# S5 rotation tables: doubling build on the scalar and vector engines, staged through DRAM in both layers, with a new generator in the mixing phase

A Trainium2 kernel in Tile, reviewed for correctness before it was run.

## The reference

~~~python
import math
import jax
import jax.numpy as jnp
from jax import lax
import numpy as np
D_MODEL = 1024
BATCH = 1
SEQ = 512
DEPTH = 2
CHUNK = 64
N_BRANCH = 4
BRANCH_WIDTH = D_MODEL // N_BRANCH
RET_HEADS = 4
RET_DV = BRANCH_WIDTH // RET_HEADS
RET_DK = RET_DV // 2
ATT_HEADS = 4
ATT_DH = BRANCH_WIDTH // ATT_HEADS
ATT_LEFT_CHUNKS = 8
ATT_MAX_REL = 128
GLA_HEADS = 4
GLA_DV = BRANCH_WIDTH // GLA_HEADS
GLA_DK = GLA_DV // 2
GLA_GATE_RANK = 16
GLA_GATE_TAU = 16.0
S5_GROUP = 16
S5_GROUPS = BRANCH_WIDTH // S5_GROUP
S5_STATE = 64
D_FF = ((8 * D_MODEL // 3 + 255) // 256) * 256
DEEPNORM_ALPHA = (2.0 * DEPTH) ** 0.25
DEEPNORM_BETA = (8.0 * DEPTH) ** -0.25
LN_EPS = 1e-5
IN_SIZES = (
    RET_HEADS * RET_DK, RET_HEADS * RET_DK, RET_HEADS * RET_DV, RET_HEADS * RET_DV,
    ATT_HEADS * ATT_DH, ATT_HEADS * ATT_DH, ATT_HEADS * ATT_DH,
    GLA_HEADS * GLA_DK, GLA_HEADS * GLA_DK, GLA_HEADS * GLA_DV, GLA_HEADS * GLA_DV,
    GLA_GATE_RANK,
    BRANCH_WIDTH,
)
IN_WIDTH = sum(IN_SIZES)
kernel_name = "hybrid_gated_streaming_encoder"
def _split_cols(h, sizes):
    out, start = [], 0
    for s in sizes:
        out.append(h[..., start:start + s])
        start += s
    return out
def _layer_norm(x, g, b):
    xf = x.astype(jnp.float32)
    mu = jnp.mean(xf, axis=-1, keepdims=True)
    var = jnp.mean(jnp.square(xf - mu), axis=-1, keepdims=True)
    y = (xf - mu) * lax.rsqrt(var + LN_EPS) * g.astype(jnp.float32) + b.astype(jnp.float32)
    return y.astype(x.dtype)
def _head_norm(o):
    mu = jnp.mean(o, axis=-1, keepdims=True)
    var = jnp.mean(jnp.square(o - mu), axis=-1, keepdims=True)
    return (o - mu) * lax.rsqrt(var + LN_EPS)
def _rotary(x, pos):
    half = x.shape[-1] // 2
    inv = 1.0 / (10000.0 ** (jnp.arange(half, dtype=jnp.float32) / half))
    ang = pos.astype(jnp.float32)[:, None] * inv[None, :]
    cos = jnp.cos(ang)[None, :, None, :]
    sin = jnp.sin(ang)[None, :, None, :]
    x1, x2 = x[..., :half], x[..., half:]
    return jnp.concatenate([x1 * cos - x2 * sin, x1 * sin + x2 * cos], axis=-1)
def _retention(q, k, v, g):
    bsz, seq = q.shape[:2]
    nc = seq // CHUNK
    pos = jnp.arange(seq)
    qf = _rotary(q.astype(jnp.float32).reshape(bsz, seq, RET_HEADS, RET_DK), pos)
    kf = _rotary(k.astype(jnp.float32).reshape(bsz, seq, RET_HEADS, RET_DK), pos) * RET_DK ** -0.5
    vf = v.astype(jnp.float32)
    log_g = jnp.log(1.0 - 2.0 ** (-5.0 - jnp.arange(RET_HEADS, dtype=jnp.float32)))
    j = jnp.arange(CHUNK, dtype=jnp.float32)
    d_intra = jnp.exp(log_g[:, None, None] * jnp.abs(j[:, None] - j[None, :]))
    xi = jnp.exp(log_g[None, :] * (j[:, None] + 1.0))
    zeta = jnp.exp(log_g[None, :] * (CHUNK - 1.0 - j[:, None]))
    decay_chunk = jnp.exp(log_g * CHUNK)
    qc = qf.reshape(bsz, nc, CHUNK, RET_HEADS, RET_DK)
    kc = kf.reshape(bsz, nc, CHUNK, RET_HEADS, RET_DK)
    vc = vf.reshape(bsz, nc, CHUNK, RET_HEADS, RET_DV)
    s = jnp.einsum('bnqhd,bnkhd->bnhqk', qc, kc) * d_intra
    o_intra = jnp.einsum('bnhqk,bnkhe->bnqhe', s, vc)
    upd = jnp.einsum('bnkhd,bnkhe->bnhde', kc * zeta[None, None, :, :, None], vc)
    def step(state, u):
        return decay_chunk[None, :, None, None] * state + u, state
    init = jnp.zeros((bsz, RET_HEADS, RET_DK, RET_DV), jnp.float32)
    _, r_prev = lax.scan(step, init, jnp.moveaxis(upd, 1, 0))
    r_prev = jnp.moveaxis(r_prev, 0, 1)
    o_cross = jnp.einsum('bnqhd,bnhde->bnqhe', qc * xi[None, None, :, :, None], r_prev)
    o = _head_norm(o_intra + o_cross).reshape(bsz, seq, RET_HEADS * RET_DV)
    return (jax.nn.silu(g.astype(jnp.float32)) * o).astype(q.dtype)
def _chunk_attention(q, k, v, rel_bias):
    bsz, seq = q.shape[:2]
    nc = seq // CHUNK
    left = ATT_LEFT_CHUNKS * CHUNK
    band = left + CHUNK
    qf = q.astype(jnp.float32).reshape(bsz, seq, ATT_HEADS, ATT_DH) * ATT_DH ** -0.5
    kp = jnp.pad(k.astype(jnp.float32).reshape(bsz, seq, ATT_HEADS, ATT_DH), ((0, 0), (left, 0), (0, 0), (0, 0)))
    vp = jnp.pad(v.astype(jnp.float32).reshape(bsz, seq, ATT_HEADS, ATT_DH), ((0, 0), (left, 0), (0, 0), (0, 0)))
    jq = jnp.arange(CHUNK)[:, None]
    pk = jnp.arange(band)[None, :]
    rel = jnp.clip(left + jq - pk, -ATT_MAX_REL, ATT_MAX_REL) + ATT_MAX_REL
    bias = rel_bias.astype(jnp.float32)[:, rel]
    def one_chunk(i):
        start = i * CHUNK
        qi = lax.dynamic_slice_in_dim(qf, start, CHUNK, axis=1)
        ki = lax.dynamic_slice_in_dim(kp, start, band, axis=1)
        vi = lax.dynamic_slice_in_dim(vp, start, band, axis=1)
        s = jnp.einsum('bqhd,bkhd->bhqk', qi, ki) + bias[None]
        valid = (start - left + jnp.arange(band)) >= 0
        s = jnp.where(valid[None, None, None, :], s, -1e30)
        p = jax.nn.softmax(s, axis=-1)
        return jnp.einsum('bhqk,bkhd->bqhd', p, vi)
    o = lax.map(one_chunk, jnp.arange(nc))
    return jnp.moveaxis(o, 0, 1).reshape(bsz, seq, ATT_HEADS * ATT_DH).astype(q.dtype)
def _gla(q, k, v, r, a_lr, w_a_up, b_a):
    bsz, seq = q.shape[:2]
    nc = seq // CHUNK
    shp_k = (bsz, nc, CHUNK, GLA_HEADS, GLA_DK)
    qc = q.astype(jnp.float32).reshape(shp_k) * GLA_DK ** -0.5
    kc = k.astype(jnp.float32).reshape(shp_k)
    vc = v.astype(jnp.float32).reshape(bsz, nc, CHUNK, GLA_HEADS, GLA_DV)
    z = a_lr.astype(jnp.float32) @ w_a_up.astype(jnp.float32) + b_a.astype(jnp.float32)
    log_a = (jax.nn.log_sigmoid(z) / GLA_GATE_TAU).reshape(shp_k)
    cum = jnp.cumsum(log_a, axis=2)
    last = cum[:, :, -1:]
    k_dec = kc * jnp.exp(last - cum)
    upd = jnp.einsum('bnchk,bnchv->bnhkv', k_dec, vc)
    g_chunk = jnp.exp(last[:, :, 0])
    def combine(a, b):
        ga, ua = a
        gb, ub = b
        return ga * gb, gb[..., None] * ua + ub
    _, states = lax.associative_scan(combine, (g_chunk, upd), axis=1)
    o = jnp.einsum('bnchk,bnhkv->bnchv', qc, states)
    o = _head_norm(o).reshape(bsz, seq, GLA_HEADS * GLA_DV)
    return (jax.nn.silu(r.astype(jnp.float32)) * o).astype(q.dtype)
def _s5(u, lam_re, lam_im, log_dt, b_re, b_im, c_re, c_im, d_skip, w_glu, b_glu):
    bsz, seq = u.shape[:2]
    f32 = jnp.float32
    uf = u.astype(f32).reshape(bsz, seq, S5_GROUPS, S5_GROUP)
    lr, li = lam_re.astype(f32), lam_im.astype(f32)
    dt = jnp.exp(log_dt.astype(f32))[:, None]
    mag = jnp.exp(lr * dt)
    ab_re, ab_im = mag * jnp.cos(li * dt), mag * jnp.sin(li * dt)
    den = lr * lr + li * li
    nr, ni = ab_re - 1.0, ab_im
    coef_re = (nr * lr + ni * li) / den
    coef_im = (ni * lr - nr * li) / den
    br, bi = b_re.astype(f32), b_im.astype(f32)
    bb_re = coef_re[..., None] * br - coef_im[..., None] * bi
    bb_im = coef_re[..., None] * bi + coef_im[..., None] * br
    bu_re = jnp.einsum('bsgi,gpi->bsgp', uf, bb_re)
    bu_im = jnp.einsum('bsgi,gpi->bsgp', uf, bb_im)
    a_re = jnp.broadcast_to(ab_re, bu_re.shape)
    a_im = jnp.broadcast_to(ab_im, bu_im.shape)
    def combine(e1, e2):
        a1r, a1i, b1r, b1i = e1
        a2r, a2i, b2r, b2i = e2
        return (a2r * a1r - a2i * a1i, a2r * a1i + a2i * a1r,
                a2r * b1r - a2i * b1i + b2r, a2r * b1i + a2i * b1r + b2i)
    _, _, xr, xim = lax.associative_scan(combine, (a_re, a_im, bu_re, bu_im), axis=1)
    y = jnp.einsum('gip,bsgp->bsgi', c_re.astype(f32), xr) - jnp.einsum('gip,bsgp->bsgi', c_im.astype(f32), xim)
    y = y.reshape(bsz, seq, BRANCH_WIDTH) + d_skip.astype(f32) * uf.reshape(bsz, seq, BRANCH_WIDTH)
    y = jax.nn.gelu(y)
    y = y * jax.nn.sigmoid(y @ w_glu.astype(f32) + b_glu.astype(f32))
    return y.astype(u.dtype)
def setup_inputs(seed: int = 0) -> dict:
    key = jax.random.key(seed)
    ks = jax.random.split(key, 28)
    f32 = jnp.float32
    def nrm(k, shape, scale):
        return jax.random.normal(k, shape, f32) * scale
    n_idx = jnp.arange(S5_STATE, dtype=f32)
    gp = (DEPTH, S5_GROUPS, S5_STATE)
    return {
        'x': nrm(ks[0], (BATCH, SEQ, D_MODEL), 1.0),
        'w_in': nrm(ks[1], (DEPTH, D_MODEL, IN_WIDTH), D_MODEL ** -0.5),
        'gla_w_a': nrm(ks[2], (DEPTH, GLA_GATE_RANK, GLA_HEADS * GLA_DK), GLA_GATE_RANK ** -0.5),
        'gla_b_a': nrm(ks[3], (DEPTH, GLA_HEADS * GLA_DK), 0.1),
        'att_rel_bias': nrm(ks[4], (DEPTH, ATT_HEADS, 2 * ATT_MAX_REL + 1), 0.1),
        's5_lambda_re': -0.5 + nrm(ks[5], gp, 0.01),
        's5_lambda_im': math.pi * n_idx + nrm(ks[6], gp, 0.01),
        's5_log_dt': jax.random.uniform(ks[7], (DEPTH, S5_GROUPS), f32, math.log(1e-3), math.log(1e-1)),
        's5_b_re': nrm(ks[8], (DEPTH, S5_GROUPS, S5_STATE, S5_GROUP), (2.0 * S5_GROUP) ** -0.5),
        's5_b_im': nrm(ks[9], (DEPTH, S5_GROUPS, S5_STATE, S5_GROUP), (2.0 * S5_GROUP) ** -0.5),
        's5_c_re': nrm(ks[10], (DEPTH, S5_GROUPS, S5_GROUP, S5_STATE), S5_STATE ** -0.5),
        's5_c_im': nrm(ks[11], (DEPTH, S5_GROUPS, S5_GROUP, S5_STATE), S5_STATE ** -0.5),
        's5_d': nrm(ks[12], (DEPTH, BRANCH_WIDTH), 1.0),
        's5_w_glu': nrm(ks[13], (DEPTH, BRANCH_WIDTH, BRANCH_WIDTH), BRANCH_WIDTH ** -0.5),
        's5_b_glu': nrm(ks[14], (DEPTH, BRANCH_WIDTH), 0.02),
        'w_gate': nrm(ks[15], (DEPTH, N_BRANCH, D_MODEL, D_MODEL), D_MODEL ** -0.5),
        'b_gate': nrm(ks[16], (DEPTH, N_BRANCH, D_MODEL), 0.02),
        'w_branch': nrm(ks[17], (DEPTH, N_BRANCH, BRANCH_WIDTH, D_MODEL), BRANCH_WIDTH ** -0.5),
        'w_out': nrm(ks[18], (DEPTH, D_MODEL, D_MODEL), D_MODEL ** -0.5 * DEEPNORM_BETA),
        'ln1_g': 1.0 + nrm(ks[19], (DEPTH, D_MODEL), 0.02),
        'ln1_b': nrm(ks[20], (DEPTH, D_MODEL), 0.02),
        'w_ffn_gate': nrm(ks[21], (DEPTH, D_MODEL, D_FF), D_MODEL ** -0.5),
        'w_ffn_up': nrm(ks[22], (DEPTH, D_MODEL, D_FF), D_MODEL ** -0.5),
        'w_ffn_down': nrm(ks[23], (DEPTH, D_FF, D_MODEL), D_FF ** -0.5 * DEEPNORM_BETA),
        'ln2_g': 1.0 + nrm(ks[24], (DEPTH, D_MODEL), 0.02),
        'ln2_b': nrm(ks[25], (DEPTH, D_MODEL), 0.02),
    }
def reference(x, w_in, gla_w_a, gla_b_a, att_rel_bias, s5_lambda_re, s5_lambda_im, s5_log_dt,
              s5_b_re, s5_b_im, s5_c_re, s5_c_im, s5_d, s5_w_glu, s5_b_glu, w_gate, b_gate,
              w_branch, w_out, ln1_g, ln1_b, w_ffn_gate, w_ffn_up, w_ffn_down, ln2_g, ln2_b):
    bsz, seq = x.shape[:2]
    for l in range(DEPTH):
        h = x @ w_in[l]
        (rq, rk, rv, rg, aq, ak, av, gq, gk, gv, gr, ga, su) = _split_cols(h, IN_SIZES)
        o_ret = _retention(rq, rk, rv, rg)
        o_att = _chunk_attention(aq, ak, av, att_rel_bias[l])
        o_gla = _gla(gq, gk, gv, gr, ga, gla_w_a[l], gla_b_a[l])
        o_s5 = _s5(su, s5_lambda_re[l], s5_lambda_im[l], s5_log_dt[l], s5_b_re[l], s5_b_im[l],
                   s5_c_re[l], s5_c_im[l], s5_d[l], s5_w_glu[l], s5_b_glu[l])
        branches = (o_ret, o_att, o_gla, o_s5)
        mixed = jax.nn.sigmoid(x @ w_gate[l, 0] + b_gate[l, 0]) * (branches[0] @ w_branch[l, 0])
        for bi in range(1, N_BRANCH):
            gate = jax.nn.sigmoid(x @ w_gate[l, bi] + b_gate[l, bi])
            mixed = mixed + gate * (branches[bi] @ w_branch[l, bi])
        x = _layer_norm(DEEPNORM_ALPHA * x + mixed @ w_out[l], ln1_g[l], ln1_b[l])
        ffn = (jax.nn.silu(x @ w_ffn_gate[l]) * (x @ w_ffn_up[l])) @ w_ffn_down[l]
        x = _layer_norm(DEEPNORM_ALPHA * x + ffn, ln2_g[l], ln2_b[l])
    return x
_drawn_inputs = setup_inputs
def setup_inputs(seed=0):
    import zlib
    import numpy as np
    out = dict(_drawn_inputs(seed))
    spreads = {}
    factors = {'gla_w_a': 3.202,
     'gla_b_a': 7.936,
     'att_rel_bias': 8.0,
     's5_lambda_re': 64.0,
     's5_lambda_im': 55.776,
     's5_log_dt': 57.304,
     's5_b_re': 64.0,
     's5_b_im': 64.0,
     's5_c_re': 64.0,
     's5_c_im': 64.0,
     's5_b_glu': 64.0,
     'b_gate': 27.719}
    for name, (base, spread) in spreads.items():
        noise = np.random.default_rng([zlib.crc32(name.encode()), seed]).standard_normal(out[name].shape)
        drawn = base * np.exp(spread * noise) if base else spread * noise
        out[name] = jnp.asarray(drawn.astype(out[name].dtype))
    for name, factor in factors.items():
        out[name] = (out[name] * factor).astype(out[name].dtype)
    return out
~~~

## The kernel before

This version passed the check below.

Parts that the change does not touch are left out, as marked.

~~~python
import math
from contextlib import ExitStack
import numpy as np
import concourse.bass as bass
import concourse.tile as tile
from concourse import mybir
from concourse._compat import with_exitstack
F32 = mybir.dt.float32
F32R = mybir.dt.float32r
AF = mybir.ActivationFunctionType
ALU = mybir.AluOpType
AX = mybir.AxisListType
P = 128
S = 512
D = 1024
L = 2
NB = 4
CH = 64
NF = 22
DFF = NF * P
ALPHA = (2.0 * L) ** 0.25
EPS = 1e-5
TWO_PI = 2.0 * math.pi
MAGIC = 12582912.0
C_ID, C_PERM, C_M, C_MASK, C_IND, C_HALF = 0, 128, 256, 384, 640, 642
C_N = 644
S_BG, S_D, S_BGLU, S_LR, S_LI, S_LDT, S_FAR = 0, 32, 34, 36, 44, 52, 60
S_LN = 64
S_N = 96
BUFS = {"a": 53, "sg": 7, "acc": 8}
LAG = 1
CAP = 7
SPARE = 3.0
HOP = 0.15
LOAD = 5.0
# ... lines 36 to 80 left out
class Metered:
    def __init__(self, pace, key, eng):
        self.pace, self.key, self.eng = pace, key, eng
    def __getattr__(self, name):
        fn = getattr(self.eng, name)
        def call(out, *a, **kw):
            ins = [x for x in (*a, *kw.values()) if isinstance(x, bass.AP)]
            r = fn(out, *a, **kw)
            self.pace.issue(self.key, name, out, ins)
            return r
        return call
def bc(ap, shape):
    return ap.broadcast_to(shape)
@with_exitstack
def trunk_kernel(ctx: ExitStack, tc: tile.TileContext, xn, xt, wt, w2, wbr, wo, wgu, wdn,
                 cst, rot, dtab, par, nbias, wa, sb, sc, wglu, lng, lnb, out):
    nc = tc.nc
    pace = Pace()
    V, G, A, T, SP = (Metered(pace, *x) for x in (
        ("V", nc.vector), ("G", nc.gpsimd), ("A", nc.scalar), ("T", nc.tensor), ("SP", nc.sync)))
    def pool(name, bufs, **kw):
        return ctx.enter_context(tc.tile_pool(name=name, bufs=bufs, **kw))
# ... lines 103 to 113 left out
    def slot(s, dt=F32, tag="a"):
        n = nm(s)
        return ap_.tile([P, 512], dt, tag=tag, name=n, bufs=BUFS[tag])
    def mm_ps(s):
        n = nm(s)
        x = psm.tile([P, 512], F32, tag="mm", name=n)
        pace.ring("mm", 3, x)
        return x
    def mx_ps(s):
        n = nm(s)
        x = psx.tile([P, 512], F32, tag="mx", name=n)
        pace.ring("mx", 5, x)
        return x
    def split(h, l, src):
        A.copy(h, src)
        V.tensor_tensor(l, src, h.bitcast(F32), ALU.subtract)
    def split_slots(s, src, tags=("a", "a")):
        h, l = slot(s + "h", F32R, tags[0]), slot(s + "l", F32R, tags[1])
# ... lines 132 to 136 left out
    XH = cp.tile([P, 8, S], F32R, name="XH")
    XL = cp.tile([P, 8, S], F32R, name="XL")
    def load_x(k):
        r = slot("xr")
        SP.dma_start(r, xt[:, k, :])
        with tc.high_priority():
            split(XH[:, k, :], XL[:, k, :], r)
    ct = cp.tile([P, C_N], F32, name="ct")
    pt = cp.tile([P, L, S_N], F32, name="pt")
# ... lines 146 to 151 left out
    hb = cp.tile([P, L, 36], F32, name="hb")
    def s5_constants(l):
        NJ = 8
        def tt(o, a, b, op):
            V.tensor_tensor(o, a, b, op)
        def t8(s):
            return sm.tile([P, NJ], F32, tag=s, name=nm(s))
        mag, cfr, cfi = t8("mag"), t8("cfr"), t8("cfi")
        dt, ld, th = t8("dt"), t8("ld"), t8("th")
        lr, li = pt[:, l, S_LR:S_LR + 8], pt[:, l, S_LI:S_LI + 8]
        A.activation(dt, pt[:, l, S_LDT:S_LDT + 8], AF.Exp)
        tt(ld, lr, dt, ALU.mult)
        tt(th, li, dt, ALU.mult)
        A.activation(mag, ld, AF.Exp)
        n9 = 9 * NJ
        w = slot("s5w")
        thk, kf, kh, sn, t1, pr, pi = (w[:, n9 * i:n9 * i + n9] for i in range(7))
        for k in range(9):
            V.tensor_scalar(thk[:, NJ * k:NJ * k + NJ], th, float(2 ** k), None, ALU.mult)
        V.tensor_scalar(kf, thk, 1.0 / TWO_PI, None, ALU.mult)
        V.tensor_scalar(kf, kf, MAGIC, None, ALU.add)
        V.tensor_scalar(kf, kf, -MAGIC, None, ALU.add)
        V.tensor_scalar(kh, kf, MAGIC * 4096.0, None, ALU.add)
        V.tensor_scalar(kh, kh, -MAGIC * 4096.0, None, ALU.add)
        tt(kf, kf, kh, ALU.subtract)
        c1 = 6.28125
        c2 = float(np.float32(np.round((TWO_PI - c1) * 2 ** 21) / 2 ** 21))
        c3 = float(np.float32(TWO_PI - c1 - c2))
        for c in (c1, c2, c3):
            for kk in (kh, kf):
                V.scalar_tensor_tensor(thk, kk, -c, thk, ALU.mult, ALU.add)
        V.tensor_scalar(thk, thk, 3.1415925, -3.1415925, ALU.min, ALU.max)
        A.activation(pi, thk, AF.Sin)
        A.activation(sn, thk, AF.Sin, scale=0.5)
        tt(t1, sn, sn, ALU.mult)
        V.tensor_scalar(pr, t1, -2.0, 1.0, ALU.mult, ALU.add)
        nr, ni, den = t8("nr"), t8("ni"), t8("den")
        a1 = t1[:, 0:NJ]
        tt(nr, mag, pr[:, 0:NJ], ALU.mult)
        V.tensor_scalar(nr, nr, -1.0, None, ALU.add)
        tt(ni, mag, pi[:, 0:NJ], ALU.mult)
        tt(den, lr, lr, ALU.mult)
        tt(a1, li, li, ALU.mult)
        tt(den, den, a1, ALU.add)
        V.reciprocal(den, den)
        tt(cfr, nr, lr, ALU.mult)
        tt(a1, ni, li, ALU.mult)
        tt(cfr, cfr, a1, ALU.add)
        tt(cfr, cfr, den, ALU.mult)
        tt(cfi, ni, lr, ALU.mult)
        tt(a1, nr, li, ALU.mult)
        tt(cfi, cfi, a1, ALU.subtract)
        tt(cfi, cfi, den, ALU.mult)
        eb, ea = slot("eb"), slot("ea")
        vb = lambda a, i, n: a[:, NJ * n * i:NJ * n * (i + 1)].rearrange("p (j n) -> p j n", n=n)
        tabs = [vb(ea, 0, 16), vb(ea, 1, 16), vb(eb, 0, 32), vb(eb, 1, 32)]
        for (er, ei, k0, lv) in ((*tabs[2:4], 0, 5), (*tabs[0:2], 5, 4)):
            G.memset(er[:, :, 0:1], 1.0)
            G.memset(ei[:, :, 0:1], 0.0)
            for k in range(lv):
                n = 2 ** k
                sh = [P, NJ, n]
                c = bc(pr[:, NJ * (k0 + k):NJ * (k0 + k + 1)].unsqueeze(2), sh)
                s = bc(pi[:, NJ * (k0 + k):NJ * (k0 + k + 1)].unsqueeze(2), sh)
                uu = ea[:, 256:256 + NJ * n].rearrange("p (j n) -> p j n", n=n)
                G.tensor_tensor(uu, ei[:, :, 0:n], s, ALU.mult)
                G.tensor_tensor(er[:, :, n:2 * n], er[:, :, 0:n], c, ALU.mult)
                G.tensor_tensor(er[:, :, n:2 * n], er[:, :, n:2 * n], uu, ALU.subtract)
                G.tensor_tensor(uu, ei[:, :, 0:n], c, ALU.mult)
                G.tensor_tensor(ei[:, :, n:2 * n], er[:, :, 0:n], s, ALU.mult)
                G.tensor_tensor(ei[:, :, n:2 * n], ei[:, :, n:2 * n], uu, ALU.add)
        return mag, cfr, cfi, tabs
    esp = dr.tile([8, 2, P, 512], F32, name="esp")
    def s5_table(j, tabs):
        v3 = lambda a: a.rearrange("p (a b) -> p a b", b=32)
        s3 = [P, 16, 32]
        er, ei, tm, tn = slot("er"), slot("ei"), slot("et"), slot("et")
        ar, ai = (bc(x[:, j, :].unsqueeze(2), s3) for x in tabs[0:2])
        br_, bi_ = (bc(x[:, j:j + 1, :], s3) for x in tabs[2:4])
        G.tensor_tensor(v3(er), ar, br_, ALU.mult)
        G.tensor_tensor(v3(tm), ai, bi_, ALU.mult)
        G.tensor_tensor(er, er, tm, ALU.subtract)
        G.tensor_tensor(v3(ei), ar, bi_, ALU.mult)
        G.tensor_tensor(v3(tn), ai, br_, ALU.mult)
        G.tensor_tensor(ei, ei, tn, ALU.add)
        return er, ei
    wdma = [None]
    def wload(src, n=1024, parts=1, between=None):
        r = wp.tile([P, 1024], F32, tag="wr", name=nm("wr"), bufs=2)
        pace.ahead = True
        h = wp.tile([P, 1024], F32R, tag="wh", name=nm("wh"))
        l = wp.tile([P, 1024], F32R, tag="wl", name=nm("wl"))
        for i in range(parts):
            c = slice(n // parts * i, n // parts * (i + 1))
            wdma[0] = SP.dma_start(r[:, c], src[:, c])
            with tc.high_priority():
                split(h[:, c], l[:, c], r[:, c])
            if between:
                between(i)
        pace.ahead = False
        return h, l
    def wload_s(src):
        hs, ls = [slot("wsh", F32R) for _ in range(2)], [slot("wsl", F32R) for _ in range(2)]
        r = wp.tile([P, 1024], F32, tag="wr", name=nm("wr"), bufs=2)
        pace.ahead = True
        SP.dma_start(r, src)
        with tc.high_priority():
            for i in range(2):
                split(hs[i], ls[i], r[:, 512 * i:512 * i + 512])
        pace.ahead = False
        return hs, ls
    def gemm_t(src, s, late=None):
        return gemm_ts([src], s, late)[0]
    def gemm_ts(srcs, s, late=None):
        wl = [wload(x) for x in srcs]
        pss = [mm_ps(s) for _ in srcs]
        for (t0, t1) in ((0, 256), (256, S)):
            for i, ((h, l), ps) in enumerate(zip(wl, pss)):
                if late and t0 == 0 and i == len(wl) - 1:
                    late()
                n = 0
                for w, xx in ((h, XH), (h, XL), (l, XH)):
                    for k in range(8):
                        T.matmul(ps[:, t0:t1], w[:, P * k:P * k + P], xx[:, k, t0:t1],
                                 start=(n == 0), stop=(n == 23))
                        n += 1
        return pss
    def gemm_n(srcs, width, pre=None, late=None):
        pss = [mm_ps("gn") for _ in range(3)] + [mx_ps("gn")]
        ws = []
        def prod(c, t):
            h, l = ws[c]
            for kk in range(2):
                k = 2 * c + kk
                for j, (xx, w) in enumerate(((XH, h), (XL, h), (XH, l))):
                    T.matmul(pss[t][:, :width], xx[:, k, P * t:P * t + P],
                             w[:, kk * width:(kk + 1) * width],
                             start=(k == 0 and j == 0), stop=(k == 7 and j == 2))
        for c in range(4):
            ws.append(wload(srcs[c], 2 * width, 2, lambda i: pre(2 * c + i)) if pre else
                      wload(srcs[c], 2 * width))
            if late and c == 2:
                late()
            for t in range(3 if late and c < 3 else 4):
                prod(c, t)
            if late and c == 2:
# ... lines 298 to 300 left out
    def layer_norm(l, w_, xh, pss, gt, bt, t, last):
        st = sm.tile([P, 2, 6], F32, tag="st", name=nm("st"))
        mv = sm.tile([P, 2], F32, tag="mv", name=nm("mv"))
        ve = sm.tile([P, 1], F32, tag="ve", name=nm("ve"))
        rs = sm.tile([P, 1], F32, tag="rs", name=nm("rs"))
# ... lines 306 to 311 left out
        if last and t == 3:
            for h in range(2):
                V.scalar_tensor_tensor(xh[h], xh[h], mv[:, 0:1], gt[h], ALU.subtract, ALU.mult)
            for h in range(2):
                V.scalar_tensor_tensor(xh[h], xh[h], rs, bt[h], ALU.mult, ALU.add)
                SP.dma_start(out[P * t:P * t + P, 512 * h:512 * h + 512], xh[h])
        elif last:
            nm_ = sm.tile([P, 1], F32, tag="nm", name=nm("nm"))
            V.scalar_tensor_tensor(nm_, mv[:, 0:1], -1.0, rs, ALU.mult, ALU.mult)
            for h, e in ((0, V), (1, G)):
                A.activation(xh[h], xh[h], AF.Identity, bias=nm_, scale=rs)
                e.tensor_tensor(xh[h], xh[h], gt[h], ALU.mult)
                e.tensor_tensor(xh[h], xh[h], bt[h], ALU.add)
                SP.dma_start(out[P * t:P * t + P, 512 * h:512 * h + 512], xh[h])
        else:
            for h in range(2):
                V.tensor_scalar(xh[h], xh[h], mv[:, 0:1], rs, ALU.subtract, ALU.mult)
        def rest():
            tp = [mx_ps("tp") for _ in range(2)]
# ... lines 331 to 335 left out
            for h in range(2):
                for k in range(4):
# ... lines 338 to 340 left out
                    if h and t == 3:
                        V.tensor_scalar(xf[h][:, cols], tp[h][:, cols], g, b, ALU.mult, ALU.add)
                    else:
                        A.activation(xf[h][:, cols], tp[h][:, cols], AF.Identity, bias=b, scale=g)
            for h in range(2):
                split(XH[:, 4 * h:4 * h + 4, P * t:P * t + P], XL[:, 4 * h:4 * h + 4, P * t:P * t + P],
# ... lines 347 to 394 left out
    def head_norm(src, o):
        src3, o3, sh = (x.rearrange("p (a e) -> p a e", e=64) if x is not None else [P, 8, 64]
                        for x in (src, o, None))
        m = sm.tile([P, 8], F32, tag="hm", name=nm("hm"))
        v = sm.tile([P, 8], F32, tag="hv", name=nm("hv"))
        r = sm.tile([P, 8], F32, tag="hr", name=nm("hr"))
# ... lines 401 to 408 left out
    def attention(l, q, k, v, br):
# ... lines 410 to 417 left out
        def scores(h, t):
# ... lines 419 to 431 left out
            m = sm.tile([P, 1], F32, tag="am", name=nm("am"), bufs=4)
            s = sm.tile([P, 1], F32, tag="as", name=nm("as"), bufs=4)
# ... lines 434 to 482 left out
    def spread(hl, order):
        x = dr.tile([3, P, 512], F32, name=nm("spr"))
# ... lines 485 to 491 left out
    def stack(r):
        y = slot("stk", F32R)
        A.copy(y[0:96, :], r[0:96, :])
        return y
    def retention(q, k, v, gate2, br):
        dt = slot("dt")
        SP.dma_start(dt, dtab)
# ... lines 499 to 525 left out
        for p in range(2):
            ot = slot("ot")
            for e in range(2):
                h = 2 * p + e
                po = mx_ps("ro")
                for s_ in range(4):
                    if todo:
                        yield from scored(*todo.pop(0))
                    yield st[h, s_]
                    for j, (a, b) in enumerate(three((v[s_], st.pop((h, s_))))):
                        T.matmul(po[:, P * s_:S], a[:, P * p:P * p + P], b,
                                 start=(s_ == 0 and j == 0), stop=(s_ == 3 and j == 2))
                A.copy(ot[64 * e:64 * e + 64, :], po[64 * e:64 * e + 64, :])
            yield [ot]
            ps = mx_ps("rn")
# ... lines 541 to 549 left out
            V.scalar_tensor_tensor(f, ps, 0.5, gate2[p], ALU.mult, ALU.mult)
            br[p] = split_slots("br", f)
    def gla_in(pss):
        gk, gv = slot("gk"), []
        ga = sm.tile([P, 4, 32], F32, tag="ga", name=nm("ga"))
        G.memset(ga[:, :, 16:32], 1.0)
        for t in range(4):
            A.copy(gk[:, P * t:P * t + P], pss[t][:, 0:P])
            A.copy(ga[:, t, 0:16], pss[t][:, 384:400])
            g = slot("gv", F32R)
            split(g[:, 0:256], g[:, 256:512], pss[t][:, 128:384])
            gv.append(g)
        return gk, ga, gv
    def gla(l, gk, ga, gv, qf, gate2, br):
        wa_t = slot("wa")
        SP.dma_start(wa_t[0:32, 0:P], wa[l])
        yield [ga]
        ps = mx_ps("ga")
        for t in range(4):
            T.transpose(ps[0:32, P * t:P * t + P], ga[:, t, :], ident)
        gat = slot("gat")
        A.copy(gat[0:32, :], ps[0:32, :])
        q = []
        for e in range(2):
# ... lines 574 to 577 left out
            split(v4[0][:, :, e, :], v4[1][:, :, e, :], v4[2][:, :, e, :])
            q.append((h, l_))
        yield [gat, wa_t]
        z = mx_ps("gz")
# ... lines 582 to 585 left out
        A.activation(e, z, AF.Abs)
        A.activation(e, e, AF.Exp, scale=-1.0)
        A.activation(e, e, AF.Ln, bias=1.0)
        V.scalar_tensor_tensor(la, z, 0.0, e, ALU.min, ALU.subtract)
        yield [la]
        ps = mx_ps("gs")
        T.matmul(ps, mlat, la, start=True, stop=True)
        A.activation(e, ps, AF.Exp)
        V.tensor_tensor(e, e, gk, ALU.mult)
        ps = mx_ps("gl")
        for t in range(4):
            T.matmul(ps[:, 2 * t:2 * t + 2], la[:, P * t:P * t + P], ind, start=True, stop=True)
        gc = sm.tile([P, 8], F32, tag="gc", name=nm("gc"))
# ... lines 599 to 601 left out
        for t in range(5):
            if t < 4:
                s = slot("gs")
                yield [*kdh, gv[t]]
                for e_ in range(2):
                    c = 2 * t + e_
                    rw = slice(64 * e_, 64 * e_ + 64)
                    ps = mx_ps("gu")
                    for j, (a, b0) in enumerate(((kdh[0], 0), (kdh[0], 256), (kdh[1], 0))):
                        T.matmul(ps[:, 0:256], a[rw, P * t:P * t + P], gv[t][rw, b0:b0 + 256],
                                 start=(j == 0), stop=(j == 2))
# ... lines 613 to 618 left out
            if t > 0:
# ... lines 620 to 622 left out
                    po = mx_ps("go")
                n = 0
                for e_ in range(2):
                    cols = slice(256 * e_, 256 * e_ + 256)
                    for a, b in three((q[e_], sts[u])):
                        T.matmul(po[:, 256 * (u % 2):256 * (u % 2) + 256], a[:, P * u:P * u + P],
                                 b[:, cols], start=(n == 0), stop=(n == 5))
                        n += 1
                if u % 2:
                    f = slot("go")
                    head_norm(po, f)
                    o.append(f)
        yield o
        for p in range(2):
            ps = mx_ps("hn")
            for t in range(4):
                c = 256 * (t % 2) + P * p
                T.transpose(ps[:, P * t:P * t + P], o[t // 2][:, c:c + P], ident)
            f = slot("hf")
            V.scalar_tensor_tensor(f, ps, 0.5, gate2[p], ALU.mult, ALU.mult)
            br[p] = split_slots("br", f)
    def s5(l, s5c, uspr, br):
        bst = {}
        def load_b(c):
            r = bst[c] = slot("sbr")
            SP.dma_start(r[0:96, :], sb[l, :, 512 * c:512 * c + 512])
        def split_b(c):
            r, b = bst[c], slot("sbs", F32R)
            A.copy(b[0:96, :], r[0:96, :])
            V.tensor_tensor(b[64:96, :], r[64:96, :], b[64:96, :].bitcast(F32), ALU.subtract)
            bst[c] = b
        mag, cfr, cfi, small = s5c
        c_f, cc, t_ = slot("scf"), slot("scc"), slot("sct")
        SP.dma_start(c_f, sc[l])
        yield [c_f]
        sh3 = [P, 8, 32]
        cv = lambda a, i: a.rearrange("p (i j c) -> p i j c", i=2, c=32)[:, i]
        fr = bc(cfr.unsqueeze(2), sh3)
        fi = bc(cfi.unsqueeze(2), sh3)
        G.tensor_tensor(cv(cc, 0), cv(c_f, 0), fr, ALU.mult)
        G.tensor_tensor(cv(t_, 0), cv(c_f, 1), fi, ALU.mult)
        G.tensor_tensor(cv(cc, 0), cv(cc, 0), cv(t_, 0), ALU.subtract)
        G.tensor_tensor(cv(cc, 1), cv(c_f, 0), fi, ALU.mult)
        G.tensor_tensor(cv(t_, 1), cv(c_f, 1), fr, ALU.mult)
        V.scalar_tensor_tensor(cv(cc, 1), cv(cc, 1), -1.0, cv(t_, 1), ALU.mult, ALU.subtract)
        yg, tabs, xs, py, ust, us = [], {}, {}, {}, {}, {}
        def load(j):
            if j % 2 == 0:
                load_b(j // 2)
            ust[j] = fetch(uspr[j // 4], 32 * (j % 4))
            if l == 0:
                tabs[j] = s5_table(j, small)
            else:
                tabs[j] = (slot("er"), slot("ei"))
                for x in range(2):
                    SP.dma_start(tabs[j][x], esp[j, x])
        def prepare(j):
            if j % 2 == 0:
                split_b(j // 2)
            ust[j] = stack(ust[j])
        def inputs(j):
            u0, g0 = 32 * (j % 4), j // 4
            cpd = slot("cpd", F32R)
            G.memset(cpd.bitcast(F32), 0.0)
            cp4 = cpd.rearrange("p (s i c) -> p s i c", s=2, i=2)
            csrc = cc.rearrange("p (i j c) -> p i j c", i=2, c=32)[:, :, j]
            split(cp4[:, 0, :, u0:u0 + 32], cp4[:, 1, :, u0:u0 + 32], csrc)
            vv = []
            u = ust.pop(j)
            for i in range(2):
                ps = mx_ps("sv")
                c0 = 256 * (j % 2) + P * i
                T.matmul(ps, bst[j // 2][0:96, c0:c0 + P], u[0:96, :], start=True, stop=True)
                vv.append(ps)
            er, ei = tabs[j]
            m1, m2, m3, m4 = (slot("sm") for _ in range(4))
            V.tensor_tensor(m1, vv[0], er, ALU.mult)
            V.tensor_tensor(m4, vv[0], ei, ALU.mult)
            V.tensor_tensor(m2, vv[1], ei, ALU.mult)
            V.tensor_tensor(m3, vv[1], er, ALU.mult)
            V.tensor_tensor(m1, m1, m2, ALU.add)
            V.tensor_tensor(m3, m3, m4, ALU.subtract)
            return cp4, m1, m2, m3, m4
        def states(j, cp4, m1, m2, m3, m4):
            er, ei = tabs.pop(j)
            mg = bc(mag[:, j:j + 1], [P, 512])
            V.tensor_tensor_scan(m2, mg, m1, 0.0, ALU.mult, ALU.add)
            V.tensor_tensor_scan(m4, mg, m3, 0.0, ALU.mult, ALU.add)
            V.tensor_tensor(m1, er, m2, ALU.mult)
            V.tensor_tensor(m3, ei, m4, ALU.mult)
            V.tensor_tensor(m1, m1, m3, ALU.subtract)
            V.tensor_tensor(m3, er, m4, ALU.mult)
            V.tensor_tensor(er, ei, m2, ALU.mult)
            V.tensor_tensor(m3, m3, er, ALU.add)
            xs[j] = cp4, split_slots("xr", m1), split_slots("xi", m3)
        def outputs(j):
            g0 = j // 4
            if j % 4 == 0:
                py[g0] = mx_ps("sy")
            if j % 4 == 2:
                us[g0] = slot("u"), slot("u")
                for i in range(2):
                    SP.dma_start(us[g0][i], uspr[g0][i])
            cp4, xr, xi = xs.pop(j)
            for i, xx in enumerate((xr, xi)):
                for n, (a, b) in enumerate(three(((0, 1), xx))):
                    T.matmul(py[g0], cp4[:, a, i, :], b, start=(j % 4 == 0 and i == 0 and n == 0),
                             stop=(j % 4 == 3 and i == 1 and n == 2))
            if j % 4 == 3:
                y, q, th = slot("sy"), slot("sq"), slot("sth")
                d = pt[:, l, S_D + g0:S_D + g0 + 1]
                for u, z in zip(us[g0], (py[g0], y)):
                    V.scalar_tensor_tensor(y, u, d, z, ALU.mult, ALU.add)
                A.activation(q, y, AF.Square, scale=math.sqrt(0.044715))
                V.scalar_tensor_tensor(q, q, 1.0, y, ALU.add, ALU.mult)
                A.activation(th, q, AF.Tanh, scale=math.sqrt(2.0 / math.pi))
                V.scalar_tensor_tensor(y, th, 1.0, y, ALU.add, ALU.mult)
                yg.append((y, split_slots("yg", y)))
        load(0)
        for j in range(8 + LAG):
            if j < 8:
                yield [ust[j], bst[j // 2]]
                prepare(j)
                yield spare(ust[j], bst[j // 2], *tabs[j])
                m = inputs(j)
                if j < 7:
                    load(j + 1)
                yield spare()
                states(j, *m)
            if j == 6:
                wg = slot("swg")
                SP.dma_start(wg, wglu[l])
            if j >= LAG:
                yield [*xs[j - LAG][1], *xs[j - LAG][2]]
                outputs(j - LAG)
        yield [wg]
        wgh = split_slots("swg", wg)
        yield [*wgh, *yg[0][1], *yg[1][1]]
        for p in range(2):
            ps = mx_ps("sg")
            n = 0
            for k in range(2):
                for a, b in three((wgh, yg[k][1])):
                    c0 = 256 * k + P * p
                    T.matmul(ps, a[:, c0:c0 + P], b, start=(n == 0), stop=(n == 5))
                    n += 1
            th = slot("sth")
            A.activation(th, ps, AF.Tanh, bias=hb[:, l, S_BGLU + p:S_BGLU + p + 1], scale=0.25)
            V.scalar_tensor_tensor(th, th, 1.0, yg[p][0], ALU.add, ALU.mult)
            br[p] = slot("brh", F32R), slot("brl", F32R)
            A.activation(br[p][0], th, AF.Copy, scale=0.25)
            V.scalar_tensor_tensor(br[p][1], th, 0.25, br[p][0].bitcast(F32), ALU.mult, ALU.subtract)
    def spare(*need):
        return lambda: max(pace.at["V"] - SPARE, pace.ready(need))
    def gate_stream(l, order, brs, mix):
        sgs, bws, acc = {}, {}, [None] * 8
        def gate(bi, i):
            pg = gemm_t(wt[l, 13 + 8 * bi + i], "pg")
            sgs[bi, i] = slot("sg", tag="sg")
            A.activation(sgs[bi, i], pg, AF.Tanh, bias=hb[:, l, 8 * bi + i:8 * bi + i + 1], scale=0.5)
        def load(bi, c):
            bws[bi, c] = slot("bwr")
            SP.dma_start(bws[bi, c], wbr[l, bi, c])
        def branch(bi, i, first, last):
            sg = sgs.pop((bi, i))
            pb = mm_ps("pb")
            n = 0
            for k in range(2):
                for a, b in three((bws[bi, i // 2], brs[bi][k])):
                    c0 = 256 * (i % 2) + P * k
                    T.matmul(pb, a[:, c0:c0 + P], b, start=(n == 0), stop=(n == 5))
                    n += 1
            if first:
                acc[i] = slot("acc", tag="acc")
                V.scalar_tensor_tensor(acc[i], sg, 1.0, pb, ALU.add, ALU.mult)
            else:
                V.scalar_tensor_tensor(sg, sg, 1.0, pb, ALU.add, ALU.mult)
                (V if last else G).tensor_tensor(acc[i], acc[i], sg, ALU.add)
            if last:
                h, l_ = slot("mh", F32R), slot("ml", F32R)
                A.activation(h, acc[i], AF.Copy, scale=0.5)
                V.scalar_tensor_tensor(l_, acc[i], 0.5, h.bitcast(F32), ALU.mult, ALU.subtract)
                mix.append((h, l_))
        todo = [(bi, i) for bi in order for i in range(8)]
        ng = nb = nl = ns = 0
        def inputs_at():
            x = brs[todo[nb][0]]
            return None if x[0] is None or x[1] is None else pace.ready([*x[0], *x[1]])
        def can():
            return 0.0 if ng < len(todo) and ng - nb < CAP else inputs_at()
        while nb < len(todo):
            yield can
            at = inputs_at()
            more = ng < len(todo) and ng - nb < CAP
            if ng - nb >= 2 and at is not None and at <= pace.at["T"] or not more:
                branch(*todo[nb], nb < 8, nb >= 24)
                nb += 1
            else:
                gate(*todo[ng])
                ng += 1
            while ns < min(nl, (nb + 6) // 2):
                c = todo[2 * ns][0], todo[2 * ns][1] // 2
                if pace.when(bws[c]) > pace.at["T"] and ns > nb // 2:
                    break
                bws[c] = split_slots("bw", bws[c])
                ns += 1
            while nl < min(len(todo), nb + 6) // 2:
                load(todo[2 * nl][0], todo[2 * nl][1] // 2)
                nl += 1
    def run(fill, *gens):
        live = [[g, next(g)] for g in (*gens, fill)]
        while live:
            at = [pace.ready(x[1]) for x in live]
            ok = [i for i, t in enumerate(at) if t is not None]
            now = [i for i in ok if at[i] <= pace.at["T"]]
            i = now[0] if now else min(ok, key=lambda j: at[j])
            try:
                live[i][1] = next(live[i][0])
# ... lines 841 to 843 left out
        for g in gens:
            yield from g
    xsp = dr.tile([S, D], F32, name="xsp")
    rest = None
    for l in range(L):
        tt_ = lambda i, s: gemm_t(wt[l, i], s)
        pv = gemm_n(w2[l, 0], 512, load_x if l == 0 else None, rest)
        vr, va = [], []
        for t in range(4):
            for c, v in enumerate((vr, va)):
                x = slot("v", F32R)
                split(x[:, 0:256], x[:, 256:512], pv[t][:, 256 * c:256 * c + 256])
                v.append((x[:, 0:256], x[:, 256:512]))
        uspr = []
        for i in range(2):
            ps = tt_(11 + i, "su")
            uspr.append(spread(split_slots("u", ps), (0, 1, 0)))
        if l == 0:
            SP.dma_start(ct, cst)
            SP.dma_start(pt, par)
            G.tensor_scalar(hb, pt[:, :, 0:36], 0.5, None, ALU.mult)
            s5c = s5_constants(0)
        aq = [split_slots("aq", tt_(4 + i, "aq")) for i in range(2)]
        ak = [split_slots("ak", tt_(6 + i, "ak")) for i in range(2)]
        if l > 0:
            rows()
            with tc.issue_after(wdma[0].ins):
                for t in range(4):
                    for h in range(2):
                        SP.dma_start(xsp[P * t:P * t + P, 512 * h:512 * h + 512], xh[t][h])
        brs = [[None, None] for _ in range(4)]
        mix = []
        rd = {}
        def ret():
            tabs = []
            for i in range(4):
                tabs.append(slot("rot"))
                SP.dma_start(tabs[i], rot[i])
            yield ()
            q = yield from rotary(tt_(0, "rq"), *tabs[0:2], (0, 1, 0))
            yield ()
            k = yield from rotary(tt_(1, "rk"), *tabs[2:4], (0, 0, 1))
            g = []
            for i in range(2):
                yield ()
                g.append(silu_of(tt_(2 + i, "rg")))
            yield lambda: None if brs[1][0] is None else 0.0
            yield from retention(q, k, vr, g, brs[0])
        def gl():
            yield lambda: None if brs[1][1] is None else 0.0
            kv = gla_in(gemm_n(w2[l, 1], 400))
            yield ()
            gq = slot("gq")
            A.activation(gq, tt_(8, "gq"), AF.Copy, scale=32.0 ** -0.5)
            g = []
            for i in range(2):
                yield ()
                g.append(silu_of(tt_(9 + i, "gr")))
            yield lambda: None if brs[0][0] is None else 0.0
            yield from gla(l, *kv, gq, g, brs[2])
        g_gate = gate_stream(l, (1, 0, 2, 3), brs, mix)
        run(g_gate, attention(l, aq, ak, va, brs[1]), ret(), gl(), s5(l, s5c, uspr, brs[3]))
        xh = [[slot("x") for _ in range(2)] for _ in range(4)]
        for t in range(4):
            for h in range(2):
                src = xn if l == 0 else xsp
                SP.dma_start(xh[t][h], src[P * t:P * t + P, 512 * h:512 * h + 512])
        gt, bt = ln_params(l, 0)
        rest, rows = proj_ln(l, 0, [m[0] for m in mix], [m[1] for m in mix], 8, wo[l], 4, 2, xh, gt, bt, False)
        gt, bt = ln_params(l, 1)
        ghs, gls = [], []
        ps = gemm_ts([wgu[l, i] for i in range(3)], "pg", rest)
        for f in range(NF):
            if f > 0:
                ps += [gemm_t(wgu[l, i], "pg") for i in range(max(3, 2 * f), 2 * f + 2)]
            pg, pu = ps[2 * f:2 * f + 2]
            if f == 1:
                rows()
            s = slot("fs")
            A.activation(s, pg, AF.Silu)
            V.tensor_tensor(s, s, pu, ALU.mult)
            h, l_ = split_slots("g", s, ("acc", "acc") if f < 4 else ("sg", "sg") if f < 7 else ("a", "a"))
            ghs.append(h)
            gls.append(l_)
            if l + 1 < L and f == 0:
                s5c = s5_constants(l + 1)
            if l + 1 < L and f % 2 == 0 and 4 <= f < 20:
                j = f // 2 - 2
                for i, x in enumerate(s5_table(j, s5c[3])):
                    SP.dma_start(esp[j, i], x)
        rest, rows = proj_ln(l, 1, ghs, gls, NF, wdn[l], 4, 2, xh, gt, bt, l == L - 1)
def _tiles(w):
    *b, k, n = w.shape
    w = w.reshape(*b, k // P, P, n // P, P)
    nb = len(b)
    w = np.moveaxis(w, nb + 2, nb)
    w = np.swapaxes(w, nb + 1, nb + 2)
    return np.ascontiguousarray(w.reshape(*b, n // P, P, k))
def _constants():
    f = np.float32
    c = np.zeros((P, C_N), f)
    i = np.arange(P)
    c[:, C_ID:C_ID + P] = np.eye(P, dtype=f)
    d = i % 32
    swap = i - d + (d + 16) % 32
    c[swap, C_PERM + i] = 1.0
    later = (i[:, None] > i[None, :]) & (i[:, None] // CH == i[None, :] // CH)
    c[:, C_M:C_M + P] = later * f(1.0 / 16)
    c[:, C_MASK:C_MASK + 256] = (i[:, None] // 32 == np.arange(256)[None, :] // 64)
    for e in range(2):
        c[:, C_IND + e] = (i // CH == e) * f(1.0 / 16)
# ... lines 955 to 959 left out
    cos = np.tile(np.concatenate([cos, cos]), (4, 1)).astype(np.float64)
    sin = np.tile(np.concatenate([-sin, sin]), (4, 1)).astype(np.float64)
# ... lines 962 to 967 left out
def _layout(inp):
# ... lines 969 to 971 left out
    cut = np.cumsum([0, 128, 128, 256, 256, 256, 256, 256, 128, 128, 256, 256, 16, 256])
    rq, rk, rv, rg, aq, ak, av, gq, gk, gv, gr, ga, su = (
        w[:, :, cut[i]:cut[i + 1]] for i in range(13))
    r = {}
    x = a["x"].reshape(S, D)
    r["xn"] = np.ascontiguousarray(x)
    r["xt"] = np.ascontiguousarray(x.T.reshape(8, P, S).transpose(1, 0, 2))
    t_in = _tiles(np.concatenate([rq, rk, rg, aq, ak, gq, gr, su], axis=2))
    gates = _tiles(a["w_gate"]).reshape(L, NB * 8, P, D)
    r["wt"] = np.concatenate([t_in, gates], axis=1)
    two = []
    for cols in ((rv, av), (gk, gv, ga)):
        c = np.concatenate(cols, axis=2)
        n = c.shape[2]
        two.append(np.ascontiguousarray(
            c.reshape(L, 4, 2, P, n).transpose(0, 1, 3, 2, 4).reshape(L, 4, P, 2 * n)))
    r["w2a"], r["w2b"] = two
# ... lines 989 to 1003 left out
    for w in range(2):
        for i, n in enumerate((f"ln{w + 1}_g", f"ln{w + 1}_b")):
            o = S_LN + 16 * w + 8 * i
            par[:, :, o:o + 8] = a[n].reshape(L, 8, P).transpose(2, 0, 1)
# ... lines 1008 to 1018 left out
    sc = np.zeros((L, 2, 64, 2, 8, 2, 16), f)
    for i, (b, c) in enumerate((("s5_b_re", "s5_c_re"), ("s5_b_im", "s5_c_im"))):
        bb = a[b].reshape(L, 8, 2, 64, 16)
        c_ = a[c].reshape(L, 8, 2, 16, 64)
# ... lines 1023 to 1041 left out
def kernel(**inputs):
# ... lines 1043 to 1046 left out
    for name, v in _layout(inputs).items():
        arrays["in_" + name] = v
        args[name] = nc.dram_tensor("in_" + name, v.shape, mybir.dt.from_np(v.dtype),
                                    kind="ExternalInput").ap()
    args["out"] = nc.dram_tensor("out_0_dram", (S, D), F32, kind="ExternalOutput").ap()
# ... lines 1052 to 1056 left out
~~~

## The change

The S5 cosine and sine tables used to be a GpSimd outer product of a 16-entry and a 32-entry table, built just before use in layer 0 and staged in DRAM for layer 1. The new code keeps only the 32-entry seed on GpSimd and grows each group's 512-entry table by four doublings shared between ScalarE and VectorE. Both layers now write tables to `esp` through the GpSimd DMA queue and fetch them with `SP`. In layer 0 a generator, `s5_tables`, makes them when VectorE has spare time, and a `made` list holds `s5` back until each table has been issued.

~~~diff
--- before.py
+++ after.py
@@ -201,41 +201,40 @@
         tt(cfi, ni, lr, ALU.mult)
         tt(a1, nr, li, ALU.mult)
         tt(cfi, cfi, a1, ALU.subtract)
         tt(cfi, cfi, den, ALU.mult)
-        eb, ea = slot("eb"), slot("ea")
-        vb = lambda a, i, n: a[:, NJ * n * i:NJ * n * (i + 1)].rearrange("p (j n) -> p j n", n=n)
-        tabs = [vb(ea, 0, 16), vb(ea, 1, 16), vb(eb, 0, 32), vb(eb, 1, 32)]
-        for (er, ei, k0, lv) in ((*tabs[2:4], 0, 5), (*tabs[0:2], 5, 4)):
-            G.memset(er[:, :, 0:1], 1.0)
-            G.memset(ei[:, :, 0:1], 0.0)
-            for k in range(lv):
-                n = 2 ** k
-                sh = [P, NJ, n]
-                c = bc(pr[:, NJ * (k0 + k):NJ * (k0 + k + 1)].unsqueeze(2), sh)
-                s = bc(pi[:, NJ * (k0 + k):NJ * (k0 + k + 1)].unsqueeze(2), sh)
-                uu = ea[:, 256:256 + NJ * n].rearrange("p (j n) -> p j n", n=n)
-                G.tensor_tensor(uu, ei[:, :, 0:n], s, ALU.mult)
-                G.tensor_tensor(er[:, :, n:2 * n], er[:, :, 0:n], c, ALU.mult)
-                G.tensor_tensor(er[:, :, n:2 * n], er[:, :, n:2 * n], uu, ALU.subtract)
-                G.tensor_tensor(uu, ei[:, :, 0:n], c, ALU.mult)
-                G.tensor_tensor(ei[:, :, n:2 * n], er[:, :, 0:n], s, ALU.mult)
-                G.tensor_tensor(ei[:, :, n:2 * n], ei[:, :, n:2 * n], uu, ALU.add)
-        return mag, cfr, cfi, tabs
+        eb, uu = slot("eb"), slot("eu")
+        er, ei = (eb[:, 256 * i:256 * i + 256].rearrange("p (j n) -> p j n", n=32) for i in range(2))
+        G.memset(er[:, :, 0:1], 1.0)
+        G.memset(ei[:, :, 0:1], 0.0)
+        for k in range(5):
+            n = 2 ** k
+            sh = [P, NJ, n]
+            c, s = (bc(x[:, NJ * k:NJ * (k + 1)].unsqueeze(2), sh) for x in (pr, pi))
+            u = uu[:, 0:NJ * n].rearrange("p (j n) -> p j n", n=n)
+            G.tensor_tensor(u, ei[:, :, 0:n], s, ALU.mult)
+            G.tensor_tensor(er[:, :, n:2 * n], er[:, :, 0:n], c, ALU.mult)
+            G.tensor_tensor(er[:, :, n:2 * n], er[:, :, n:2 * n], u, ALU.subtract)
+            G.tensor_tensor(u, ei[:, :, 0:n], c, ALU.mult)
+            G.tensor_tensor(ei[:, :, n:2 * n], er[:, :, 0:n], s, ALU.mult)
+            G.tensor_tensor(ei[:, :, n:2 * n], ei[:, :, n:2 * n], u, ALU.add)
+        return (mag, cfr, cfi), (er, ei, pr, pi)
     esp = dr.tile([8, 2, P, 512], F32, name="esp")
-    def s5_table(j, tabs):
-        v3 = lambda a: a.rearrange("p (a b) -> p a b", b=32)
-        s3 = [P, 16, 32]
-        er, ei, tm, tn = slot("er"), slot("ei"), slot("et"), slot("et")
-        ar, ai = (bc(x[:, j, :].unsqueeze(2), s3) for x in tabs[0:2])
-        br_, bi_ = (bc(x[:, j:j + 1, :], s3) for x in tabs[2:4])
-        G.tensor_tensor(v3(er), ar, br_, ALU.mult)
-        G.tensor_tensor(v3(tm), ai, bi_, ALU.mult)
-        G.tensor_tensor(er, er, tm, ALU.subtract)
-        G.tensor_tensor(v3(ei), ar, bi_, ALU.mult)
-        G.tensor_tensor(v3(tn), ai, br_, ALU.mult)
-        G.tensor_tensor(ei, ei, tn, ALU.add)
-        return er, ei
+    def s5_table(j, small):
+        er_, ei_, pr, pi = small
+        er, ei, t = slot("er"), slot("ei"), slot("et")
+        A.copy(er[:, 0:32], er_[:, j, :])
+        A.copy(ei[:, 0:32], ei_[:, j, :])
+        for k in range(5, 9):
+            n = 2 ** k
+            c, s = (x[:, 8 * k + j:8 * k + j + 1] for x in (pr, pi))
+            t1, t2 = t[:, 0:n], t[:, 256:256 + n]
+            A.activation(t1, ei[:, 0:n], AF.Identity, scale=s)
+            A.activation(t2, ei[:, 0:n], AF.Identity, scale=c)
+            V.scalar_tensor_tensor(er[:, n:2 * n], er[:, 0:n], c, t1, ALU.mult, ALU.subtract)
+            V.scalar_tensor_tensor(ei[:, n:2 * n], er[:, 0:n], s, t2, ALU.mult, ALU.add)
+        for i, x in enumerate((er, ei)):
+            nc.gpsimd.dma_start(esp[j, i], x)
     wdma = [None]
     def wload(src, n=1024, parts=1, between=None):
         r = wp.tile([P, 1024], F32, tag="wr", name=nm("wr"), bufs=2)
         pace.ahead = True
@@ -640,9 +639,14 @@
                 T.transpose(ps[:, P * t:P * t + P], o[t // 2][:, c:c + P], ident)
             f = slot("hf")
             V.scalar_tensor_tensor(f, ps, 0.5, gate2[p], ALU.mult, ALU.mult)
             br[p] = split_slots("br", f)
-    def s5(l, s5c, uspr, br):
+    def s5_tables(small, made):
+        for j in range(8):
+            yield spare()
+            s5_table(j, small)
+            made.append(j)
+    def s5(l, s5c, uspr, br, made):
         bst = {}
         def load_b(c):
             r = bst[c] = slot("sbr")
             SP.dma_start(r[0:96, :], sb[l, :, 512 * c:512 * c + 512])
@@ -650,9 +654,9 @@
             r, b = bst[c], slot("sbs", F32R)
             A.copy(b[0:96, :], r[0:96, :])
             V.tensor_tensor(b[64:96, :], r[64:96, :], b[64:96, :].bitcast(F32), ALU.subtract)
             bst[c] = b
-        mag, cfr, cfi, small = s5c
+        mag, cfr, cfi = s5c
         c_f, cc, t_ = slot("scf"), slot("scc"), slot("sct")
         SP.dma_start(c_f, sc[l])
         yield [c_f]
         sh3 = [P, 8, 32]
@@ -669,14 +673,11 @@
         def load(j):
             if j % 2 == 0:
                 load_b(j // 2)
             ust[j] = fetch(uspr[j // 4], 32 * (j % 4))
-            if l == 0:
-                tabs[j] = s5_table(j, small)
-            else:
-                tabs[j] = (slot("er"), slot("ei"))
-                for x in range(2):
-                    SP.dma_start(tabs[j][x], esp[j, x])
+            tabs[j] = (slot("er"), slot("ei"))
+            for x in range(2):
+                SP.dma_start(tabs[j][x], esp[j, x])
         def prepare(j):
             if j % 2 == 0:
                 split_b(j // 2)
             ust[j] = stack(ust[j])
@@ -737,18 +738,19 @@
                 V.scalar_tensor_tensor(q, q, 1.0, y, ALU.add, ALU.mult)
                 A.activation(th, q, AF.Tanh, scale=math.sqrt(2.0 / math.pi))
                 V.scalar_tensor_tensor(y, th, 1.0, y, ALU.add, ALU.mult)
                 yg.append((y, split_slots("yg", y)))
+        yield lambda: 0.0 if made else None
         load(0)
         for j in range(8 + LAG):
             if j < 8:
                 yield [ust[j], bst[j // 2]]
                 prepare(j)
                 yield spare(ust[j], bst[j // 2], *tabs[j])
                 m = inputs(j)
+                yield lambda: max(0.0, pace.at["V"] - SPARE) if j == 7 or j + 1 in made else None
                 if j < 7:
                     load(j + 1)
-                yield spare()
                 states(j, *m)
             if j == 6:
                 wg = slot("swg")
                 SP.dma_start(wg, wglu[l])
@@ -861,9 +863,9 @@
         if l == 0:
             SP.dma_start(ct, cst)
             SP.dma_start(pt, par)
             G.tensor_scalar(hb, pt[:, :, 0:36], 0.5, None, ALU.mult)
-            s5c = s5_constants(0)
+            s5c, small = s5_constants(0)
         aq = [split_slots("aq", tt_(4 + i, "aq")) for i in range(2)]
         ak = [split_slots("ak", tt_(6 + i, "ak")) for i in range(2)]
         if l > 0:
             rows()
@@ -901,9 +903,11 @@
                 g.append(silu_of(tt_(9 + i, "gr")))
             yield lambda: None if brs[0][0] is None else 0.0
             yield from gla(l, *kv, gq, g, brs[2])
         g_gate = gate_stream(l, (1, 0, 2, 3), brs, mix)
-        run(g_gate, attention(l, aq, ak, va, brs[1]), ret(), gl(), s5(l, s5c, uspr, brs[3]))
+        made = [] if l == 0 else list(range(8))
+        run(g_gate, *([s5_tables(small, made)] if l == 0 else []), attention(l, aq, ak, va, brs[1]),
+            ret(), gl(), s5(l, s5c, uspr, brs[3], made))
         xh = [[slot("x") for _ in range(2)] for _ in range(4)]
         for t in range(4):
             for h in range(2):
                 src = xn if l == 0 else xsp
@@ -925,13 +929,11 @@
             h, l_ = split_slots("g", s, ("acc", "acc") if f < 4 else ("sg", "sg") if f < 7 else ("a", "a"))
             ghs.append(h)
             gls.append(l_)
             if l + 1 < L and f == 0:
-                s5c = s5_constants(l + 1)
+                s5c, small = s5_constants(l + 1)
             if l + 1 < L and f % 2 == 0 and 4 <= f < 20:
-                j = f // 2 - 2
-                for i, x in enumerate(s5_table(j, s5c[3])):
-                    SP.dma_start(esp[j, i], x)
+                s5_table(f // 2 - 2, small)
         rest, rows = proj_ln(l, 1, ghs, gls, NF, wdn[l], 4, 2, xh, gt, bt, l == L - 1)
 def _tiles(w):
     *b, k, n = w.shape
     w = w.reshape(*b, k // P, P, n // P, P)
~~~

## The check

The check is the build for the chip, then a run in the instruction-level simulator with its race detector on. The run must end, and the outputs must be finite and agree with the reference within bounds. The ways it can end:

A. it passes
B. a data race: two accesses to the same memory (SBUF, PSUM or DRAM) that nothing orders, a PSUM bank conflict among them
C. a semaphore race: a wait that different increments can meet, or an increment or clear that is not ordered with a wait and can change what the wait sees
D. deadlock or hang: instructions wait on each other for ever, whether the build finds the cycle, the simulator stops, or the run times out
E. NaN or inf turns up in an output or on the way
F. wrong values: finite, but they differ from the reference by more than the check allows
G. a read of memory that was never written or still holds another tile's data, or an access out of bounds
H. the build refuses the kernel: no space, an operand or instruction that the hardware rules do not allow, or a check of the builder such as low-precision accumulation
I. the chip stops the program with an error

## The review, before the run

**DRAM staging `esp` (highest risk).** The writer is `nc.gpsimd.dma_start(esp[j, i], x)` and the reader is `SP.dma_start(tabs[j][x], esp[j, x])`. The Trainium skill's "DMA: Bandwidth & Descriptors" says that only a completion wait orders two DMAs, so the read must be traced after the write.
- `made.append(j)` follows the emission of table j.
- `load(0)` stands behind `0.0 if made else None`, and `load(j + 1)` behind `j + 1 in made`.
- The framework therefore sees write then read and adds the wait. Layer 1's rewrite during the FFN is traced after layer 0's reads, so the write-after-read edge exists too.
- The DMA bypasses the `Metered` wrapper. Only the pacing estimate loses its record. Reads of unrecorded DRAM such as `xt` already went through `SP`.
- Source and destination are both F32 `[128, 512]`, so there is no cast.

**Generator scheduling.** `min(ok, ...)` fails if no generator is ready. `s5_tables` yields `spare()`, which always gives a number, so `made` always fills. Layer 1 starts with `list(range(8))`. The lambda reads `j` while its generator is paused, so it sees the current trip. At j = 7 the test short-circuits.

**Slots of tag "a" (53), least trusted.**
- `s5_constants` holds `w`, `eb`, `uu` at its peak: three, as before with `w`, `eb`, `ea`.
- Afterwards `w` (for `pr`, `pi`) and `eb` stay: two, as before with `ea`, `eb`. In layer 0 they now end with the eighth table instead of the last `load`.
- `s5_table` takes three slots (`er`, `ei`, `et`) instead of four, and `er` and `ei` end with the DMA. `load` takes two instead of four in layer 0.
- In the FFN, `g` pairs from f = 7 take up to 30 slots, beside eight `xh` slots, the norm parameters and these two plus three. That is one fewer than before at each table build.
- The layer 0 interleaving of attention, retention, GLA and S5 shifts, and much of their code is out of view. Layer 0 now resembles layer 1, which already loaded from `esp`, plus a few slots early on. No count grows, but the exact peak cannot be proved.

**PSUM.** `inputs(j)` drains both `sv` tiles before the yield. Only `py[g0]` stays open across yields, as before. The `mx` ring of five gains no new holder.

**Indices.**
- The seed levels use k = 0..4 and n up to 16, so `uu` needs 128 columns. Each half of `eb` holds 8×32 = 256.
- The doublings use n = 32, 64, 128, 256. `t1` covers 0:256 and `t2` covers 256:512. Writes reach column 512 exactly.
- The scalar column is `8 * k + j`, at most 71 of 72.
- Every column read has been written: 0:32 by the copies, and n:2n before the next level reads it.

**Algebra.** `er[n:2n] = er·c − ei·s` and `ei[n:2n] = er·s + ei·c` are the right angle sums. Both read only columns 0:n, so there is no overlap with the output. Reuse of `t1` and `t2` across levels is a tracked ScalarE/VectorE dependency.

**Numerics.** Per the skill's "ScalarE: Activation LUTs", ACTIVATE computes `func(scale * in + bias)`, and scale may be a per-partition `[128,1]` operand. `AF.Identity` with `scale=rs` was already in use. All work is fp32, with four more rounding levels at most. With `s5_log_dt` scaled by 57.304, `dt` underflows to zero, so the angles are 0 and the tables are ones and zeros. Rounding there cannot matter.

**Operands.** Everything starts at partition 0, so VectorE's input quadrants agree. GpSimd touches no PSUM. No pool or PSUM tile is added.

**Return shapes.** Both callers unpack `s5c, small`; `s5` takes three values and `s5_table` four. `s5_table` is called for f = 4..18, giving j = 0..7.

Chances: A 84%, B 2%, C 1%, D 6%, E 1%, F 1%, G 1%, H 3%, I 1%.
Forecast: A.

## The result

The version passed the check. It also gave the right result on a Trainium2 chip.

## Which parts matter

Each of these was run through the same check:

- the change without its part at lines 205 to 237 (from `eb, ea = slot("eb"), slot("ea")`) of the kernel before: was refused by the build ("ValueError: too many values to unpack (expected 2) /   line 1056, in kernel: _emit(tc, args) /   line 1044, in _emit: trunk_kernel(tc, w2=_W2(), **a)")

## Why

**`esp` between the two DMA queues.** `nc.gpsimd.dma_start(esp[j, i], x)` writes and `SP.dma_start(tabs[j][x], esp[j, x])` reads. In layer 0, trace order decides what the framework sees. `made.append(j)` comes after `s5_table(j, small)`. `load(0)` stands behind `0.0 if made else None`, and `load(j + 1)` behind `j + 1 in made`. Each write is therefore recorded before its read, and the derived wait runs from write to read. The race detector was on and reported nothing.

Dropping the first gate would let `load(0)` be traced before any table was issued. The read would then find DRAM that was never written (not run). For layer 1, the FFN of layer 0 calls `s5_table(f // 2 - 2, small)` before layer 1's `s5` starts, so the full list in `made` is truthful. An empty list there would never let `s5` become ready, since layer 1 adds no `s5_tables` (not run).

**Generator liveness.** `s5_tables` waits only on `spare()`. The old `s5` already used that call with no arguments, so it returns a number. The condition on `made` can always be met, and at j = 7 it is true without the list.

**Table arithmetic.** The seed fills columns 0:32. Levels 5 to 8 have n = 32, 64, 128, 256 and fill up to column 512. Each level reads only 0:n, which is already complete, and writes n:2n. `t1` and `t2` occupy separate halves of `t`. The scalar column `8 * k + j` matches the layout that `thk` is built with. `er·c − ei·s` and `er·s + ei·c` are the angle sums.

**Slots.** A standalone table build takes three slots where it took four. `w` and `eb` now stay, where `ea` and `eb` stayed before. In layer 0, counted in trace order, the old `load(j + 1)` built four slots beside the pair `tabs[j]`: 6. The new `s5_tables` runs only while `s5` is paused at a yield, where at most one pair is live: 2 + 3 = 5. In execution, engines and DMAs overlap, so neither figure is a bound: a table under construction can, for example, coexist with two loaded pairs, which makes 7. The build accepted it; the exact peak cannot be counted, since parts of the other generators are left out.

**What the run with a part left out shows.** Restoring the old lines 205 to 237 gives "too many values to unpack (expected 2)". The old function returns four values and the new callers take two. This shows that the parts must go together and says nothing about ordering or numerics.

**What the evidence does not settle.** `s5_log_dt` lies between about −6.9 and −2.3 before scaling. Times 57.304 it lies between about −396 and −132, and its fp32 exponential is zero. Then `th` is 0, `mag` and `pr` are 1, and `nr`, `ni`, `cfr`, `cfi` are 0. `cc` is zero, so the S5 state path adds nothing to `py` whatever numbers the tables hold, as long as the states stay finite. The value comparison therefore cannot confirm the doubling. That rests on the algebra and indices above. A layer 1 read that met layer 0's table would also show no wrong value; only the ordering checks guard it.

## On a chip

The skill page on DMA says that the completion semaphore is the ordering a kernel author has between DMAs. The version did give the right result on a Trainium2 chip. With `cc` zero for these inputs (from the code), that result does not test the table values there either.

## The review in hindsight

The forecast was right. The deciding step was tracing `made.append(j)` against the two conditions in `s5`, which fixes write before read for every table of layer 0. With `spare()` always giving a number, the wait can also always be met.

Two steps stopped short. "No count grows, but the exact peak cannot be proved" agrees with trace order in layer 0, where the old `load` built four slots beside one pair and the new generator builds three beside at most one. It did not count the overlap in execution, where a table under construction can live beside `tabs[j]` and `tabs[j + 1]`, seven in all.

The numerics paragraph found that `dt` is zero but stopped at "Rounding there cannot matter". Following the zero into `nr`, `ni`, `cfr`, `cfi` and `cc` shows more: no table content that keeps the states finite can change the output. That makes wrong values from the tables even less likely to be caught, and it limits what a pass proves about them.

## What to carry to other kernels

When data moves from on-chip tiles to a DRAM stage that DMAs write and read, on one queue or on two, and the framework derives its waits from trace order, check that each write is traced before its read in every layer or phase, and that the condition guarding the read can always come true. When a producer becomes a separate generator, recount slots with producer and consumer alive together. Before trusting a value check on a rewritten table, follow the test inputs to see whether the table can affect the output at all.
